# A change to a kernel

A Trainium2 kernel in raw Bass. Each change is traced through the code before it is run; then its result is given, and at the end why.

## The inputs

From the reference program:

~~~python
D_MODEL = 1024
BATCH = 1
SEQ = 256
DEPTH = 2
N_MEM = 256
HEAD_DIM = 64
MIX_WIDTH = D_MODEL
MEM_HEADS = 4
MEM_WIDTH = MEM_HEADS * HEAD_DIM
MAIN_WIDTH = MIX_WIDTH - MEM_WIDTH
SB_HEADS = MAIN_WIDTH // HEAD_DIM
CONV_WIDTH = 3
D_FF = -(-8 * D_MODEL // (3 * 256)) * 256
N_A_LAYERS = DEPTH // 2
N_B_LAYERS = DEPTH - N_A_LAYERS
BLOCK_Q = 128
EPS = 1e-6
CHUNK = 64
N_META = 16
Q_BLOCK = 128
N_MIXERS = 3
NEG_INF = -1e30
REL_BUCKETS = 32
REL_MAX_DIST = 128
REL_HEADS = 16
D_FF_2 = 2816
A_HEADS = 8
A_HD = 64
A_VD = 2 * A_HD
B_HEADS = 16
B_Q_RANK = 256
B_KV_RANK = 256
B_VD = 64
IDX_HEADS = 8
IDX_DIM = 64
TOPK_MAX = 256
C_Q_HEADS = 16
C_KV_HEADS = 2
C_GROUP = C_Q_HEADS // C_KV_HEADS
C_HD = 64
WINDOW = 128
WINDOW_CHUNKS = -(-WINDOW // CHUNK)
C_BEHIND = WINDOW_CHUNKS * CHUNK
_drawn_inputs = setup_inputs
def setup_inputs(seed=0):
    out = dict(first_inputs(seed))
    for name, value in second_inputs(seed + 1).items():
        if name != "x":
            out[name + "_2"] = value
    return out
def setup_inputs(seed=0):
    import zlib
    import numpy as np
    out = dict(_drawn_inputs(seed))
    spreads = {}
    factors = {'kv_norm': 2.742, 'mem_norm': 5.979, 'b_q_norm_2': 8.0}
    for name, (base, spread) in spreads.items():
        noise = np.random.default_rng([zlib.crc32(name.encode()), seed]).standard_normal(out[name].shape)
        drawn = base * np.exp(spread * noise) if base else spread * noise
        out[name] = __import__('jax').numpy.asarray(drawn.astype(out[name].dtype))
    for name, factor in factors.items():
        out[name] = (out[name] * factor).astype(out[name].dtype)
    return out
~~~

## The kernel

This version passes the check below. Parts that the changes do not touch are left out, as marked.

~~~python
from contextlib import ExitStack
import numpy as np
import concourse.bass as bass
from concourse import mybir
F32 = mybir.dt.float32
F32R = mybir.dt.float32r
ACT = mybir.ActivationFunctionType
ALU = mybir.AluOpType
AX = mybir.AxisListType
P = 128
D = 1024
KT = D // P
SEQ = 256
META = 16
TOK = META + SEQ
REAL = slice(META, TOK)
ALL = slice(0, TOK)
F = 2816
FT = F // P
HD = 64
MAIN = 768
MT = MAIN // P
MEM = 256
EPS = 1e-6
HEADS = 16
NEG = -1e30
TAKEN = -3e38
TOPK = 64
SLOT = 3 * KT * P
SPAN = 2 * TOK - 1
KEYS_A = META + P
QA, QB = slice(META, META + P), slice(META + P, TOK)
# ... lines 33 to 38 stand in the diff
           (-2, -2, 2), (-1, -1, 1), (0, 0, 0), (1, 1, 17), (2, 2, 18), (3, 3, 19), (4, 4, 20), (5, 5, 21),
           (6, 6, 22), (7, 7, 23), (8, 11, 24), (12, 15, 25), (16, 22, 26), (23, 31, 27), (32, 45, 28),
           (46, 63, 29), (64, 90, 30), (91, 271, 31)]
G_MIX, G_KV, G_MEM, G_FFN, G_FINAL, G_FFN1, G_LNMIX, G_FFN2 = 0, 16, 24, 32, 48, 56, 72, 88
G_FIRST = G_FFN
G_CONV, G_LATENT, G_BQ = 104, 122, 126
G_REBASE = P
class Stage:
    def __init__(self, name, count, dmas, size):
        self.name, self.count, self.dmas, self.size, self.first = name, count, dmas, size, None
class Chunks:
    def __init__(self, stages):
        self.stages, self.at, self.landed = stages, [], []
        total = [0, 0]
        for st in stages:
            st.first = len(self.at)
            for i in range(st.count):
                g = len(self.at)
                total[g % 2] += 16 * st.dmas if g > 1 else 0
                self.at.append((st, i))
                self.landed.append(total[g % 2])
def plan():
    triple = KT * P * 3
    names = [("mem0", 2, 3, triple), ("conv", MT, 3, triple), ("wo0", 4, 2, 2 * KT * P),
             ("up0", FT, 1, 2 * KT * P), ("down0", KT, 1, F),
             ("mem1", 2, 3, triple), ("stick", MT, 3, triple), ("wo1", 4, 2, 2 * KT * P),
             ("up1", FT, 1, 2 * KT * P), ("down1", KT, 1, F),
             ("up2", FT, 1, 2 * KT * P), ("down2", KT, 1, F),
             ("diff", 8, 3, triple), ("wo2", 4, 2, 2 * KT * P),
             ("up3", FT, 1, 2 * KT * P), ("down3", KT, 1, F),
             ("up4", FT, 1, 2 * KT * P), ("down4", KT, 1, F),
# ... lines 70 to 73 left out
def two_blocks(nc, A, out):
    st, chunks = plan()
    ctx = ExitStack()
    def sb(name, shape, dt=F32, where=ctx):
        return where.enter_context(nc.sbuf_tensor(name, shape, dt))
    def sem(name):
        return ctx.enter_context(nc.semaphore(name))
    with ctx:
# ... lines 82 to 98 left out
        vis = sb("vis", [P, LOGB])
        with ExitStack() as one:
            mg_hi, mg_lo = sb("mg_hi", [P, KT, MEM], F32R, one), sb("mg_lo", [P, KT, MEM], F32R, one)
            kv_hi, kv_lo = sb("kv_hi", [P, KT, SEQ], F32R, one), sb("kv_lo", [P, KT, SEQ], F32R, one)
            rstd_m = sb("rstd_m", [P, MEM], F32, one)
            with ExitStack() as ph:
                act1_both = sb("act1_both", [P, 2, FT, SEQ], F32R, ph)
                pair1 = sb("pair1", [P, 2, 2, SEQ], F32, ph)
                gate1, up1 = pair1[:, 0, :, :], pair1[:, 1, :, :]
            with ExitStack() as ph:
                xin, memin = sb("xin", [P, 2, D], F32, ph), sb("memin", [P, 2, D], F32, ph)
                metain = sb("metain", [META, D], F32, ph)
                vecs, vecs2 = sb("vecs", [P, P], F32, ph), sb("vecs2", [4, P], F32, ph)
            with ExitStack() as ph:
                qkv = sb("qkv", [P, 2, 3, SEQ], F32, ph)
                cu, cy = sb("cu", [P, 2, SEQ + 2], F32, ph), sb("cy", [P, 2, SEQ], F32, ph)
                vn, pm, ptm = sb("vn", [P, 2, P], F32, ph), sb("pm", [P, 4, MEM], F32, ph), sb("ptm", [P, 2, 2 * SEQ], F32, ph)
                nm1, sm1, rs1 = (sb(n, [P, 4], F32, ph) for n in ("nm1", "sm1", "rs1"))
                zm, sl = (sb(n, [P, 2, 384], F32, ph) for n in ("zm", "sl"))
                spl_hi, spl_lo = (sb(n, [P, 2, 384], F32R, ph) for n in ("spl_hi", "spl_lo"))
                tri_r, ones_r = (sb(n, [P, P], F32R, ph) for n in ("tri_r", "ones_r"))
                causal = sb("causal", [P, 384], F32, ph)
                row_sq = sb("row_sq", [P, 2, D], F32, ph)
                row_sums, row_sum = sb("row_sums", [P, 2, 2], F32, ph), sb("row_sum", [P, 2], F32, ph)
                diag = sb("diag", [P, 2, 2, P], F32, ph)
                rbT, brow = sb("rbT", [HEADS, 32], F32, ph), sb("brow", [HEADS, SPAN], F32, ph)
        bias = sb("bias", [P, HEADS, LOG])
        with ExitStack() as ph:
            act2_both = sb("act2_both", [P, 2, FT, TOK], F32R, ph)
            pair2 = sb("pair2", [P, 2, 2, TOK], F32, ph)
# ... lines 129 to 138 stand in the diff
        with ExitStack() as ph:
            kk = sb("kk", [P, 2, TOK], F32, ph)
            kk_hi, kk_lo = sb("kk_hi", [P, 2, TOK], F32R, ph), sb("kk_lo", [P, 2, TOK], F32R, ph)
            cq_hi, cq_lo = sb("cq_hi", [P, 2, SEQ], F32R, ph), sb("cq_lo", [P, 2, SEQ], F32R, ph)
            kid, wi, top = sb("kid", [P, TOK], F32, ph), sb("wi", [P, 2, 8], F32, ph), sb("top", [P, 2, 8], F32, ph)
            rel, score, vb = sb("rel", [P, 2, LOGB], F32, ph), sb("score", [P, LOGB], F32, ph), sb("vb", [P, 3, D], F32, ph)
            lq, rq = sb("lq", [P, 4], F32, ph), sb("rq", [P, 2, 4], F32, ph)
            bpt0, pair_rows = sb("bpt0", [P, SEQ], F32, ph), sb("pair_rows", [2 * META, 2], F32, ph)
            with ExitStack() as sub:
                ck, cks = (sb(n, [P, 2, TOK], F32, sub) for n in ("ck", "cks"))
                qi = sb("qi", [P, 4, SEQ], F32, sub)
                cq, cqs = (sb(n, [P, 2, SEQ], F32, sub) for n in ("cq", "cqs"))
                kd, kds, rck = (sb(n, [P, TOK], F32, sub) for n in ("kd", "kds", "rck"))
                rcq, rkd = sq[:, 0, :], sq[:, 1, :]
                wiT = sb("wiT", [8, SEQ], F32, sub)
                ckn = sb("ckn", [P, 2, TOK], F32, sub)
                ckn_hi, ckn_lo = (sb(n, [P, 2, META + TOK], F32R, sub) for n in ("ckn_hi", "ckn_lo"))
            with ExitStack() as sub:
                qs = sb("qs", [P, 2, 4, SEQ], F32, sub)
                bl = sb("bl", [P, 3, LOGB, 2], F32, sub)
                bnm, bsm, brs = (sb(n, [P, 2, 2, 2], F32, sub) for n in ("bnm", "bsm", "brs"))
                bpt = sb("bpt", [P, 2, 384], F32, sub)
        ot = bias[:, 0:5, :].rearrange("p h c -> p (h c)")[:, 0:2 * D].rearrange("p (t n) -> p t n", n=D)
        gated_sq, gated_ssq = gate1, up1[:, 0, :]
        meta_sq, meta_ssq = up1[:, 1, 0:KT * META], up1[:, 1, KT * META:KT * META + META]
        final_rstd, input_ssq = sq[:, 0, :], sq[:, 1, :]
        bank = ctx.enter_context(nc.psum_tensor("bank", [P, 8, 512], F32))
        scratch = nc.dram_tensor("bias_rows", [HEADS, SPAN], F32, kind="Internal").ap()
        skewed = nc.dram_tensor("bias_copies", [P, HEADS, SPAN], F32, kind="Internal").ap()
        landed = [sem(f"landed{s}") for s in range(2)]
# ... lines 169 to 200 left out
        a_sq, a_sums, a_rms, a_qk, a_vt, a_v = (sem(n) for n in ("a_sq", "a_sums", "a_rms", "a_qk", "a_vt", "a_v"))
        a_logits, a_max, a_exp, a_pd, a_turned, a_pt = (sem(n) for n in ("a_logits", "a_max", "a_exp", "a_pd", "a_turned", "a_pt"))
        a_o, a_osq, a_osum, a_orms, a_oy = (sem(n) for n in ("a_o", "a_osq", "a_osum", "a_orms", "a_oy"))
# ... lines 204 to 212 left out
        padded, a_sq_hi, a_sq_lo = sem("padded"), sem("a_sq_hi"), sem("a_sq_lo")
# ... lines 214 to 307 left out
        def _(sp):
# ... lines 309 to 337 left out
            def pack_squares(c):
                sp.wait_ge(b_sq, rows_squared(c))
                for e, rows in enumerate((slice(0, HD), slice(HD, P))):
                    for piece, source in ((1, rows), (3, slice(HD - rows.start, P - rows.start))):
                        sp.dma_start(qs[rows, c % 2, piece, :], qs[source, c % 2, 2 * e, :]).then_inc(b_rows, 16)
# ... lines 343 to 390 left out
            def load_bias(i):
                for col, q0, rows in ((COL_A, META, P), (COL_B, META + P, P), (COL_M, 0, META)):
                    windows = bass.AP(skewed.tensor, TOK - 1 - q0, [[HEADS * SPAN - 1, rows], [SPAN, HEADS], [1, width(col)]])
                    sp.dma_start(bias[0:rows, bass.ds(2 * i, 2), col], windows[:, bass.ds(2 * i, 2), :]).then_inc(bias_in, 16)
# ... lines 395 to 438 left out
        def _(gp):
            steps = [0]
            def settle(ins):
                steps[0] += 1
                ins.then_inc(g_step, 1)
                gp.wait_ge(g_step, steps[0])
            def split(g, a, b):
                slot, t = g % 2, slice(a, b)
                gp.wait_ge(head_ready, g + 1)
                return gp.tensor_tensor(w_lo[slot][:, t], raw[slot][:, t], w_hi[slot][:, t].bitcast(F32), ALU.subtract)
# ... lines 449 to 498 left out
            def split_uv():
                gp.wait_ge(uv_hi_ready, 1)
                gp.tensor_tensor(uv_lo[:, :, :, :], uv[:, :, :, :], uv_hi[:, :, :, :].bitcast(F32), ALU.subtract).then_inc(uv_ready, 1)
# ... lines 502 to 518 left out
            gp.tensor_tensor(w_lo[1][:, n:2 * n], raw[1][:, n:2 * n], w_hi[1][:, n:2 * n].bitcast(F32),
                             ALU.subtract).then_inc(second_rest[1], 1)
# ... lines 521 to 529 left out
            def feed_forward(f):
                with gp.Fori(0, FT // 2) as i:
                    for s in range(2):
# ... lines 533 to 538 left out
                        gp.tensor_tensor(tile(f.lo, c, f.act_cols), up, tile(f.hi, c, f.act_cols).bitcast(F32),
                                         ALU.subtract).then_inc(act_ready, 1)
# ... lines 541 to 547 left out
            def split_chunks(layer):
                for c in SHARED[layer]:
                    g = st[f"mem{layer}"].first + c
                    gp.wait_ge(rest_ready, g)
                    if layer and c >= 4:
                        t = slice(0, KT * P)
                        gp.wait_ge(stick_head, c - 3)
                        gp.tensor_tensor(w_lo[g % 2][:, t], raw[g % 2][:, t], w_hi[g % 2][:, t].bitcast(F32), ALU.subtract)
                        split(g, KT * P, place(g)[0].size).then_inc(rest_ready, 1)
                    else:
                        split(g, 0, place(g)[0].size).then_inc(rest_ready, 1)
            split_chunks(0)
            sums(2)
            gp.wait_ge(rows_stored, 16)
            feed_forward(ffns[0])
            gp.wait_ge(weights_used, st["mem1"].first)
            gp.tensor_copy(tri_r[:, :], tri[:, :])
            gp.tensor_copy(ones_r[:, :], ones[:, :]).then_inc(stick_consts, 1)
            settle(gp.memset(causal[:, :], 0.0))
            gp.affine_select(out=causal[:, 0:SEQ], in_=causal[:, 0:SEQ], compare_op=ALU.is_gt, fill=NEG, base=0,
                             pattern=[[1, SEQ]], channel_multiplier=-1)
            gp.affine_select(out=causal[:, SEQ:384], in_=causal[:, SEQ:384], compare_op=ALU.is_gt, fill=NEG, base=0,
                             pattern=[[1, P]], channel_multiplier=-1).then_inc(stick_consts, 1)
            split_chunks(1)
            gp.wait_ge(y_ready, 2 * KT)
            gp.memset(bias[:, :, COL_M], 0.0).then_inc(bias_cleared, 1)
            sums(4)
            feed_forward(ffns[1])
            g, n = st["up2"].first + 2, KT * P
            gp.wait_ge(rest_ready, g)
            split(g, n, 3 * n // 2)
            gp.wait_ge(gate_rest, ffns[2].acts + 3)
            split(g, 3 * n // 2, 2 * n).then_inc(rest_ready, 1)
# ... lines 581 to 588 stand in the diff
                split(g, n, 2 * n)
                gp.wait_ge(tile_rest, first_tiles(st["diff"], c))
                split(g, 2 * n, 3 * n).then_inc(rest_ready, 1)
            g = st["wo2"].first + 1
            gp.wait_ge(tile_head, 5)
            gp.tensor_tensor(w_lo[g % 2][:, 0:n], raw[g % 2][:, 0:n], w_hi[g % 2][:, 0:n].bitcast(F32), ALU.subtract).then_inc(wo2_tile, 1)
            sums(8)
            feed_forward(ffns[3])
            for r in range(2):
                gp.dma_start(uv[:, r, :, :], A["b_w_uv_2"][0][:, r * P:(r + 1) * P, :].rearrange("h p n -> p h n")).then_inc(uv_in, 16)
            feed_forward(ffns[4])
            gp.wait_ge(weights_used, st["win"].first + 1)
            gp.memset(bpt0[:, :], 0.0)
            gp.memset(vb[:, 0, :], 0.0).then_inc(padded, 1)
            def add_squares(c):
                gp.wait_ge(drained, st["uq"].first + c + 1)
                gp.tensor_tensor(qs[:, c % 2, 0:4:2, :], qs[:, c % 2, 0:4:2, :], qs[:, c % 2, 1:4:2, :], ALU.add).then_inc(b_sq, 1)
            def add_rows(c):
                gp.wait_ge(b_rows, 64 * (c - PACK_FROM + 1))
                gp.tensor_tensor(qs[:, c % 2, 1, :], qs[:, c % 2, 1, :], qs[:, c % 2, 3, :], ALU.add).then_inc(b_sq, 1)
            gp.wait_ge(i_ckn_hi, 1)
            for e in range(2):
                t = slice(e, 2 * META, 2)
                gp.tensor_tensor(ckn_lo[:, :, t], ckn[:, :, 0:META], ckn_hi[:, :, t].bitcast(F32), ALU.subtract)
            t = slice(2 * META, META + TOK)
            gp.tensor_tensor(ckn_lo[:, :, t], ckn[:, :, REAL], ckn_hi[:, :, t].bitcast(F32), ALU.subtract).then_inc(i_low_keys, 1)
            gp.wait_ge(rest_ready, st["uq"].first + 1)
            split(st["uq"].first + 1, 0, st["uq"].size).then_inc(rest_ready, 1)
            for c in range(2):
                add_squares(c)
# ... lines 619 to 621 left out
            gp.tensor_tensor(kk_lo[:, :, :], kk[:, :, :], kk_hi[:, :, :].bitcast(F32), ALU.subtract).then_inc(i_low_keys, 1)
# ... lines 623 to 640 left out
        def _(act):
            steps = [0]
            def settle(ins):
                steps[0] += 1
                ins.then_inc(a_step, 1)
                act.wait_ge(a_step, steps[0])
# ... lines 647 to 798 left out
            def diff_mixer():
                first = st["diff"].first
                def tiles_head(c, t, signal):
                    g = first + c
                    act.wait_ge(landed[g % 2], chunks.landed[g])
                    act.wait_ge(weights_used, g - 1)
                    act.activation(w_hi[g % 2][:, t], raw[g % 2][:, t], ACT.Copy).then_inc(signal, 1)
                def head_of_output(b):
                    act.wait_ge(a_oy, b + 1)
                    act.activation(y_hi[:, b, :], oy[:, :], ACT.Copy).then_inc(y_hi_ready, 1)
                def output_tile_head(q, signal):
                    g, t = first + 9, slice(q * KT * P, (q + 1) * KT * P)
                    act.wait_ge(landed[g % 2], chunks.landed[g])
                    act.wait_ge(weights_used, g - 1)
                    act.activation(w_hi[g % 2][:, t], raw[g % 2][:, t], ACT.Copy).then_inc(signal, 1)
                def squares(i):
                    act.wait_ge(parts_read, 2 * mixer_order(st["diff"], i) + 2)
                    if i:
                        act.wait_ge(a_sq_lo, i)
                        act.wait_ge(a_sums, i)
                    act.activation(asq[:, :, :], aqkv[:, i % 2, 0:2, :], ACT.Square).then_inc(a_sq, 1)
                for i in range(10):
                    h, b = i - 1, i - 2
                    if 0 <= h < 8:
                        act.wait_ge(a_sums, h + 1)
                        settle(act.activation(qk_norms, qk_norms, ACT.Ln, bias=eps[:, 0:1], scale=1.0 / HD))
                        act.activation(qk_norms, qk_norms, ACT.Exp, scale=-0.5).then_inc(a_rms, 1)
                    if i == 8:
                        output_tile_head(0, tile_head)
                    elif b > 0:
                        head_of_output(b - 1)
                    if 1 <= i < 7:
# ... lines 831 to 838 stand in the diff
                    if 1 <= i < 7:
                        tiles_head(i + 1, slice(KT * P, 3 * KT * P), head_ready)
                    if i == 7:
                        squares(7)
                    if b >= 0:
                        act.wait_ge(a_o, b + 1)
                        act.activation(osq[:, :], bank[:, 5, 0:TOK], ACT.Square).then_inc(a_osq, 1)
                    if 0 <= h < 8:
# ... lines 847 to 854 stand in the diff
                        act.activation(asq_hi[:, :, :], asq[:, :, :], ACT.Copy).then_inc(a_sq_hi, 1)
                    if 0 <= h < 8:
                        act.wait_ge(a_max, h + 1)
                        for t, c in enumerate((COL_A, COL_B, COL_M)):
                            for m in range(2):
                                ins = act.activation(al[:, m, c], al[:, m, c], ACT.Exp, bias=anm[:, t, m:m + 1], accum_out=asm[:, t, m:m + 1])
                        ins.then_inc(a_exp, 1)
                    if b >= 0:
                        act.wait_ge(a_osum, b + 1)
                        settle(act.activation(oln[:, :], bank[:, 3, 0:TOK], ACT.Ln, bias=eps[:, 0:1], scale=1.0 / P))
                        act.activation(oln[:, :], oln[:, :], ACT.Exp, scale=-0.5).then_inc(a_orms, 1)
                    if i == 6:
                        split_ahead(first + 6)
                    if i == 8:
                        tile_ahead(st["wo2"])
                head_of_output(7)
            def values(n):
                act.wait_ge(i_vb, n + 1)
                if n == 0:
                    act.wait_ge(padded, 2)
                    act.wait_ge(rows_paired, 1)
                k, half = width(KEY_TILES[n // 2]), n % 2
                if n < 2:
                    for e in range(2):
                        heads = bank[0:2 * META, VALUE_BANKS[n], :].rearrange("p (h e n) -> p h e n", e=2, n=HD)[:, :, e, :]
                        to = vb[0:2 * META, 0, half * 512:(half + 1) * 512].rearrange("p (h e n) -> p h e n", e=2, n=HD)[:, :, e, :]
                        ins = act.activation(to, heads, ACT.Copy, scale=pair_rows[:, e:e + 1])
                    ins.then_inc(i_vb_out, 1)
                    return
                act.activation(vb[0:k, n // 2, half * 512:(half + 1) * 512], bank[0:k, VALUE_BANKS[n], :], ACT.Copy).then_inc(i_vb_out, 1)
# ... lines 885 to 1120 left out
        def _(v):
            steps = [0]
            def settle(ins):
                steps[0] += 1
                ins.then_inc(v_step, 1)
                v.wait_ge(v_step, steps[0])
            def split(stage, pair, s):
# ... lines 1128 to 1133 left out
                v.tensor_tensor(w_lo[slot][:, 0:n], raw[slot][:, 0:n], w_hi[slot][:, 0:n].bitcast(F32), ALU.subtract).then_inc(rest_ready, 1)
            def split_gate(ups, pair, s):
                slot = (ups.first + s) % 2
                v.wait_ge(gate_head, ups.acts + 2 * pair + s + 1)
                v.tensor_tensor(w_lo[slot][:, GATE], raw[slot][:, GATE], w_hi[slot][:, GATE].bitcast(F32), ALU.subtract).then_inc(gate_rest, 1)
            def split_up(ups, pair, s):
                slot = (ups.first + s) % 2
                v.wait_ge(head_ready, ups.first + 2 * pair + s + 1)
                v.tensor_tensor(w_lo[slot][:, UP], raw[slot][:, UP], w_hi[slot][:, UP].bitcast(F32), ALU.subtract).then_inc(rest_ready, 1)
# ... lines 1143 to 1145 left out
            def prepare(e, d, s, src):
                if prep_targets[e]:
                    v.wait_ge(xg_hi_ready, xg_first[e] + (d // 2 * 2 + 2 if e < 2 else d + 1))
                for t, (hi, lo, gain, cols) in enumerate(prep_targets[e]):
                    ins = v.scalar_tensor_tensor(out=tile(lo, d, cols), in0=src, scalar=column(gains, gain + d),
                                                 in1=tile(hi, d, cols).bitcast(F32), op0=ALU.mult, op1=ALU.subtract)
                    if t == len(prep_targets[e]) - 1:
                        ins.then_inc(xg_ready, 1)
            def tile_ahead(n):
                slot = (outs[n][0].first + 2) % 2
                v.wait_ge(tile_head, (3, 4, 6, 7)[n])
                v.tensor_tensor(w_lo[slot][:, AHEAD], raw[slot][:, 0:KT * P], w_hi[slot][:, AHEAD].bitcast(F32),
                                ALU.subtract).then_inc(tile_rest, 1)
            def first_tile_of(g):
                t = slice(0, KT * P)
                v.wait_ge(diff_head, g - st["diff"].first - 1)
                v.tensor_tensor(w_lo[g % 2][:, t], raw[g % 2][:, t], w_hi[g % 2][:, t].bitcast(F32), ALU.subtract).then_inc(tile_rest, 1)
# ... lines 1163 to 1166 left out
            def split_first_tile(g):
                v.wait_ge(tile_head, g + 1)
                v.tensor_tensor(w_lo[g][:, first_tile], raw[g][:, first_tile], w_hi[g][:, first_tile].bitcast(F32),
                                ALU.subtract).then_inc(tile_rest, 1)
# ... lines 1171 to 1184 left out
            v.tensor_tensor(w_lo[0][:, second_tile_of], raw[0][:, second_tile_of], w_hi[0][:, second_tile_of].bitcast(F32),
                            ALU.subtract).then_inc(second_rest[0], 1)
# ... lines 1187 to 1209 left out
            def lambda_ends():
                v.wait_ge(lam_exp, 1)
                settle(v.tensor_tensor(lam[:, :], edots[:, 0:1], edots[:, 1:2], ALU.subtract))
# ... lines 1213 to 1235 left out
            def stick_chain(u, take):
# ... lines 1237 to 1246 left out
                v.tensor_tensor(spl_lo[:, :, :], soft_tail, spl_hi[:, :, :].bitcast(F32), ALU.subtract).then_inc(s_soft_lo, 1)
                take(1)
                v.wait_ge(s_tails, u + 1)
                v.tensor_tensor(zm[:, :, :], zm[:, :, :], bank[:, 6:8, 0:384], ALU.subtract).then_inc(s_loga, 1)
                take(2)
            def pair_end(y_n, d):
                v.wait_ge(y_hi_ready, y_n + 1)
                v.tensor_tensor(y_lo[:, d, REAL], bank[:, 3, 0:SEQ], y_hi[:, d, REAL].bitcast(F32), ALU.subtract).then_inc(y_ready, 1)
# ... lines 1255 to 1263 left out
            def first_mixers(layer, e):
# ... lines 1265 to 1269 left out
                def take_part(u, p):
                    if u < 2:
                        factor, scale = (rstd_m[:, :], None) if p < 2 else (rstd[:, REAL], HD ** -0.5)
                        take(m, u, p, qkv[:, u % 2, (1, 2, 0)[p], :], bank[:, p, 0:SEQ], factor, scale)
                    elif u < 2 + MT:
                        take(main, u - 2, p, qkv[:, u % 2, p, :], bank[:, p, 0:SEQ], rstd[:, REAL])
                take_part(0, 0)
                take_part(0, 1)
# ... lines 1278 to 1281 left out
                take_part(0, 2)
                if not layer:
                    copy_others()
                for c in range(2 + MT):
                    def next_part(p):
                        take_part(c + 1, p)
# ... lines 1288 to 1293 left out
                        mem_chain(2 * layer + c, next_part, split_next)
                        if not layer:
                            (other_inputs if c == 0 else lambda_ends)()
                        pair_end(y0 + c, 6 + c)
                    elif layer:
                        stick_chain(c - 2, next_part)
                        if c == MT + 1:
                            tile_ahead(1)
                        pair_end(y0 + c, c - 2)
                    else:
                        v.wait_ge(drained, m.first + c + 1)
                        convolve(c - 2)
                        next_part(0)
                        split_next()
                        next_part(1)
                        v.wait_ge(y_hi_ready, y0 + c + 1)
                        v.tensor_tensor(y_lo[:, c - 2, REAL], cy[:, c % 2, :], y_hi[:, c - 2, REAL].bitcast(F32), ALU.subtract).then_inc(y_ready, 1)
                        next_part(2)
                if not layer:
                    tile_ahead(0)
            def diff_mixer():
                stage = st["diff"]
                tiles = tuple(enumerate((COL_A, COL_B, COL_M)))
                v.wait_ge(rstd_ready, 8)
                v.wait_ge(bias_ready, 1)
                def scale_queries_and_keys(h):
                    v.wait_ge(a_rms, h + 1)
                    for m in range(2):
                        ins = v.scalar_tensor_tensor(out=aqkv[:, h % 2, m, :], in0=aqkv[:, h % 2, m, :], scalar=small[:, 1 + m:2 + m],
                                                     in1=qk_norms[:, m, :], op0=ALU.mult, op1=ALU.mult)
                    ins.then_inc(a_qk, 1)
# ... lines 1325 to 1330 stand in the diff
                        if i < 8:
# ... lines 1332 to 1342 stand in the diff
                        elif h == 6:
                            v.wait_ge(rest_ready, stage.first + h + 2)
                            split_ahead(stage.first + h)
                        v.wait_ge(a_logits, h + 1)
                        settle(v.tensor_tensor(al[:, :, :], bank[:, 6:8, 0:LOG], bias[:, h:HEADS:8, :], ALU.add))
                        for t, c in tiles:
                            ins = v.tensor_reduce(anm[:, t, :], al[:, :, c], AX.X, ALU.max, negate=True)
                        ins.then_inc(a_max, 1)
                        if h == 7:
                            rest_of_output(b - 1)
# ... lines 1353 to 1366 stand in the diff
                        for t, c in tiles:
                            ins = v.tensor_scalar(apd[:, c], al[:, 1, c], ars[:, t, 1:2], None, ALU.mult)
                        settle(ins)
                        for t, c in tiles:
                            ins = v.scalar_tensor_tensor(out=apd[:, c], in0=al[:, 0, c], scalar=ars[:, t, 0:1], in1=apd[:, c],
                                                         op0=ALU.mult, op1=ALU.add)
                        ins.then_inc(a_pd, 1)
                    if i == 7:
                        scale_queries_and_keys(7)
                    take_part(2)
                    if i == 9:
                        tile_ahead(2)
                    if b >= 0:
                        v.wait_ge(a_orms, b + 1)
                        v.wait_ge(y_ready, 2 * KT + b)
                        v.scalar_tensor_tensor(out=oy[:, :], in0=bank[:, 5, 0:TOK], scalar=small[:, 0:1], in1=oln[:, :],
                                               op0=ALU.mult, op1=ALU.mult).then_inc(a_oy, 1)
                rest_of_output(7)
            def index():
                win, uqi, uq = st["win"].first, st["uqi"].first, st["uq"].first
                v.wait_ge(rstd_ready, 11)
                v.wait_ge(i_cq_raw, 1)
                v.tensor_tensor(cq[:, :, :], bank[:, 3:5, 0:SEQ], across(rstd[:, REAL], 2), ALU.mult).then_inc(drained, 1)
                v.wait_ge(weights_used, win + 1)
                v.scalar_tensor_tensor(out=wiT[:, :], in0=bank[0:8, 5, REAL], scalar=8 ** -0.5, in1=rstd[0:8, REAL],
                                       op0=ALU.mult, op1=ALU.mult).then_inc(i_w, 1)
                for rows in (0, 32):
                    v.tensor_tensor(kd[rows:rows + 32, :], bank[HD + rows:HD + rows + 32, 5, 0:TOK], rstd[0:32, :], ALU.mult)
                v.tensor_tensor(kd[HD:P, :], bank[HD:P, 5, 0:TOK], rstd[HD:P, :], ALU.mult).then_inc(i_kid, 1)
                split_ahead(win)
# ... lines 1397 to 1402 left out
                v.tensor_tensor(cq_lo[:, :, :], cq[:, :, :], cq_hi[:, :, :].bitcast(F32), ALU.subtract).then_inc(i_cq_ready, 1)
# ... lines 1404 to 1439 left out
            def pick_mixer():
# ... lines 1441 to 1444 left out
                def low_queries(c):
                    hi, lo = late_queries(c)
                    v.wait_ge(drained, first + c + 1)
                    v.tensor_tensor(lo, banks[:, :, P:SEQ], hi.bitcast(F32), ALU.subtract).then_inc(b_q_lo, 1)
# ... lines 1449 to 1469 left out
                for i in range(1, 12):
# ... lines 1471 to 1474 left out
                    if i >= 4:
                        v.wait_ge(y_hi_ready, 3 * KT + i - 3)
                        v.tensor_tensor(y_lo[:, i - 4, REAL], bank[:, 2, HD:HD + SEQ], y_hi[:, i - 4, REAL].bitcast(F32),
                                        ALU.subtract).then_inc(y_ready, 1)
# ... lines 1479 to 1491 left out
            def second_tile(n):
# ... lines 1493 to 1495 left out
                v.tensor_tensor(w_lo[g % 2][:, t], raw[g % 2][:, t], w_hi[g % 2][:, t].bitcast(F32), ALU.subtract).then_inc(rest_ready, 1)
# ... lines 1497 to 1524 left out
            def feed_forward(f, before_last=None):
# ... lines 1526 to 1544 left out
                def split_halves():
                    slot, half = downs.first % 2, F // 2
                    for q, (there, count, signal) in enumerate(((half_head, f.n + 1, half_rest), (head_ready, downs.first + 1, rest_ready))):
                        t = slice(q * half, (q + 1) * half)
                        v.wait_ge(there, count)
                        v.tensor_tensor(w_lo[slot][:, t], raw[slot][:, t], w_hi[slot][:, t].bitcast(F32), ALU.subtract).then_inc(signal, 1)
# ... lines 1551 to 1592 left out
                if e == 5:
                    v.wait_ge(meta_hi, 1)
                    for d in range(KT):
                        v.scalar_tensor_tensor(out=xg_lo[:, d, 0:META], in0=x[:, d, 0:META], scalar=column(gains, G_FFN1 + d),
                                               in1=xg_hi[:, d, 0:META].bitcast(F32), op0=ALU.mult, op1=ALU.subtract)
# ... lines 1598 to 1640 left out
        def _(pe):
# ... lines 1642 to 1678 left out
            def turn(to, src, rows=P):
                return pe.transpose(out=to, in_=src, identity=ident[0:rows, 0:rows])
            pe.wait_ge(ident_ready, 1)
            def fill(n):
                for _ in range(n):
                    turn(bank[:, 6, 0:P], ident[:, :])
            fill(13)
            def turn_inputs(n, src):
                for t in range(2):
                    ins = turn(input_tile(n)[:, t * P:(t + 1) * P], src[:, t, n % KT * P:(n % KT + 1) * P])
                if n % 2:
                    ins.then_inc(turned, 1)
            for half in range(2):
# ... lines 1692 to 1694 left out
                if half == 0:
                    fill(2)
                    pe.wait_ge(vec_first, 48)
                    turn(bank[:, 7, 0:G_FIRST], vecs[0:G_FIRST, :], G_FIRST).then_inc(vecs_turned, 1)
# ... lines 1699 to 1713 left out
            def other_inputs():
                pe.wait_ge(vec_in, 16 * 14)
                pe.wait_ge(x_copied, 2)
                turn(bank[:, 6, 0:P], vecs[:, :])
                turn(bank[:, 6, P:P + 3], vecs2[0:3, :], 3).then_inc(vecs_turned, 1)
                pe.wait_ge(meta_in, 16)
                for d in range(KT):
                    ins = turn(bank[:, 5, d * META:(d + 1) * META], metain[:, d * P:(d + 1) * P], META)
# ... lines 1722 to 1724 left out
            def turn_values(g, q):
                pe.wait_ge(drained, g + 1)
                for t in range(2):
                    ins = turn(bank[:, 6, t * P:(t + 1) * P], qkv[:, q, 2, t * P:(t + 1) * P])
                ins.then_inc(v_turned, 1)
            def mem_steps(u, g, q, mixer, y_n):
# ... lines 1731 to 1737 left out
                def turn_probs():
                    pe.wait_ge(m_probs, u + 1)
                    pe.wait_ge(v_ready, attends("mem", u) + 1)
                    for e in range(2):
                        for t in range(2):
                            for k in range(2):
                                ins = turn(bank[:, 6 + e, k * SEQ + t * P:k * SEQ + (t + 1) * P],
# ... lines 1745 to 1875 left out
                        else:
                            early(layer, p, range(EARLY if p == 2 else EARLY + 1))
                        if u == 0 and layer and p == 0:
                            stats(e)
                        if u == 0 and not layer:
                            (x_turned, lambda: row_stats(1), other_inputs)[p]()
                        if steps[p + 1] and (u, p) != (1, 1):
                            steps[p + 1]()
                    if u < 2:
                        steps = mem_steps(2 * layer + u, g, u % 2, mixer_order(m, u), n)
                    else:
                        steps = stick_steps(u - 2, g, u % 2, mixer_order(main, u - 2), n) if layer and u < 2 + MT else [None] * 4
            def diff_steps(h):
                q = h % 2
                def sums():
                    if h:
                        pe.wait_ge(a_max, h)
                    else:
                        pe.wait_ge(padded, 1)
                    if h == 7:
                        pe.wait_ge(a_sq, 8)
                        for m in range(2):
                            ins = mm(bank[:, 6 + m, 0:TOK], lhsT=halves[:, :], rhs=asq[:, m, :], start=True, stop=True)
                        ins.then_inc(a_sums, 1)
                        return
                    pe.wait_ge(a_sq_lo, h + 1)
                    for m in range(2):
                        mm(bank[:, 6 + m, 0:TOK], lhsT=halves_r[:, :], rhs=asq_hi[:, m, :], start=True, stop=False)
                        ins = mm(bank[:, 6 + m, 0:TOK], lhsT=halves_r[:, :], rhs=asq_lo[:, m, :], start=False, stop=True)
                    ins.then_inc(a_sums, 1)
# ... lines 1906 to 1912 stand in the diff
                def logits():
                    pe.wait_ge(a_qk, h + 1)
                    for col, queries in ((COL_A, QA), (COL_B, QB), (COL_M, slice(0, P))):
                        for m in range(2):
                            ins = mm(bank[:, 6 + m, col], lhsT=aqkv[half(m), q, 0, queries], rhs=aqkv[half(m), q, 1, 0:width(col)],
                                     start=True, stop=True)
# ... lines 1919 to 1940 stand in the diff
                return sums, turn_values, logits, turn_probs, outputs, out_sums
            def diff_mixer():
                stage, steps = st["diff"], [diff_steps(h) for h in range(8)]
                for i in range(8):
                    def part(p, tiles=range(KT)):
                        mixer_part(stage, i, p, xg, ALL, operand(7) if i == 0 and p == 0 else None, tiles)
                        if i == 0 and p == 0:
                            stats(7)
                    sums, turn_values, logits, _, _, _ = steps[i - 1] if i else [None] * 6
                    _, _, _, turn_probs, outputs, out_sums = steps[i - 2] if i > 1 else [None] * 6
                    for step in (lambda: part(0), sums, lambda: part(1), turn_probs,
                                 lambda: part(2, range(4)), logits, turn_values, outputs, lambda: part(2, range(4, KT)), out_sums):
                        if step:
                            step()
                sums, turn_values, logits, turn_probs, outputs, out_sums = steps[7]
                early(2, 0, range(5))
                sums()
                early(2, 1, range(5))
                steps[6][3]()
                logits()
                turn_values()
                steps[6][4]()
                early(2, 2, range(5))
                steps[6][5]()
                for p in range(3):
                    early(2, p, range(5, EARLY))
                early(2, 3, range(4))
                turn_probs()
                early(2, 3, range(4, EARLY))
                outputs()
# ... lines 1971 to 1976 left out
            def index():
# ... lines 1978 to 1994 left out
                for t in range(2):
                    ins = turn(bank[:, 7, t * 8:(t + 1) * 8], wiT[:, t * P:(t + 1) * P], 8)
# ... lines 1997 to 2060 left out
            def pick_steps(c):
# ... lines 2062 to 2101 left out
                def turn_probs():
# ... lines 2103 to 2107 left out
                    for e in range(2):
                        for i, a in enumerate((META, KEYS_A + META, KEYS_A + META + P)):
                            turn(bank[:, 5 + e, i * P:(i + 1) * P], bl[:, c % 3, a:a + P, e])
                    for i, a in enumerate((0, KEYS_A)):
                        ins = turn(bank[0:2 * META, 7, i * P:(i + 1) * P], bl[:, c % 3, a:a + META, :].rearrange("p m e -> p (m e)"))
# ... lines 2113 to 2344 left out
            def output(n):
                for i, d in enumerate(range(KT - LAST, KT) if n else range(KT - LAST)):
                    pe.wait_ge(drained, ffns[5].downs.first + d + 1)
                    for t in range(2):
                        ins = turn(turned_output(n, t)[:, i * P:(i + 1) * P], x[:, d, META + t * P:META + (t + 1) * P])
# ... lines 2350 to 2365 left out
~~~

## The check

Each version is built for the chip and then run in the instruction-level simulator with its race detector on. The run must end, and the outputs must be finite and agree with the reference within bounds. A version can fail by a data race, a semaphore race, a deadlock, NaN or inf, wrong values, a read of memory that it has not written, or a refusal by the build. The simulator fills memory that was never written with NaN and refuses most reads of bytes that still belong to an earlier tile.

## Change 1, to the kernel above

~~~diff
--- before.py
+++ after.py
@@ -33,6 +33,7 @@
 COL_A, COL_B, COL_M = slice(0, KEYS_A), slice(KEYS_A, KEYS_A + TOK), slice(KEYS_A + TOK, KEYS_A + TOK + META)
 LOG = KEYS_A + TOK + META
 LOGB = KEYS_A + TOK
+STACK = [slice(32 * r, 32 * r + META) for r in range(3)]
 KEY_TILES = (slice(0, META), QA, QB)
 BUCKETS = [(-271, -91, 15), (-90, -64, 14), (-63, -46, 13), (-45, -32, 12), (-31, -23, 11), (-22, -16, 10),
            (-15, -12, 9), (-11, -8, 8), (-7, -7, 7), (-6, -6, 6), (-5, -5, 5), (-4, -4, 4), (-3, -3, 3),
@@ -129,10 +130,10 @@
             gate2, up2 = pair2[:, 0, :, :], pair2[:, 1, :, :]
         with ExitStack() as ph:
             aqkv = sb("aqkv", [P, 2, 3, TOK], F32, ph)
-            asq, avn = sb("asq", [P, 2, TOK], F32, ph), sb("avn", [P, 3, P], F32, ph)
+            asq, avn = sb("asq", [P, 2, TOK], F32, ph), sb("avn", [P, 2, P], F32, ph)
             al, apd = sb("al", [P, 2, LOG], F32, ph), sb("apd", [P, LOG], F32, ph)
             anm, asm, ars = (sb(n, [P, 3, 2], F32, ph) for n in ("anm", "asm", "ars"))
-            apt, apt0 = sb("apt", [P, 384], F32, ph), sb("apt0", [P, TOK], F32, ph)
+            apt, apt0, avn0 = sb("apt", [P, 384], F32, ph), sb("apt0", [P, TOK], F32R, ph), sb("avn0", [P, P], F32R, ph)
             osq, oln, oy = (sb(n, [P, TOK], F32, ph) for n in ("osq", "oln", "oy"))
             asq_hi, asq_lo = (sb(n, [P, 2, TOK], F32R, ph) for n in ("asq_hi", "asq_lo"))
             halves_r = sb("halves_r", [P, P], F32R, ph)
@@ -581,8 +582,9 @@
             feed_forward(ffns[2])
             gp.wait_ge(weights_used, st["diff"].first)
             gp.tensor_copy(halves_r[:, :], halves[:, :])
-            gp.memset(apt0[:, :], 0.0)
-            gp.memset(avn[:, 0, :], 0.0).then_inc(padded, 1)
+            settle(gp.memset(apt[:, 0:TOK], 0.0))
+            gp.tensor_copy(apt0[:, :], apt[:, 0:TOK])
+            gp.tensor_copy(avn0[:, :], apt[:, 0:P]).then_inc(padded, 1)
             for c in range(2, 8):
                 g, n = st["diff"].first + c, KT * P
                 gp.wait_ge(rest_ready, g)
@@ -831,8 +833,9 @@
                         tiles_head(i + 1, slice(0, KT * P), diff_head)
                     if b >= 0:
                         act.wait_ge(a_turned, b + 1)
-                        act.activation(apt[:, :], bank[:, 3, 0:384], ACT.Copy)
-                        act.activation(apt0[0:META, :], bank[0:META, 4, 0:TOK], ACT.Copy).then_inc(a_pt, 1)
+                        act.activation(apt0[STACK[0], :], bank[0:META, 4, 0:TOK], ACT.Copy).then_inc(a_pt, 1)
+                        act.activation(apt0[STACK[2], :], bank[0:META, 4, 0:TOK], ACT.Copy)
+                        act.activation(apt[:, :], bank[:, 3, 0:384], ACT.Copy).then_inc(a_pt, 1)
                     if i == 8:
                         head_of_output(b - 1)
                         output_tile_head(1, head_ready)
@@ -847,8 +850,9 @@
                         act.wait_ge(a_vt, h + 1)
                         if not h:
                             act.wait_ge(padded, 1)
-                        act.activation(avn[0:META, 0, :], bank[0:META, 4, 0:P], ACT.Copy)
-                        act.activation(avn[:, 1:3, :], bank[:, 4, P:3 * P].rearrange("p (a b) -> p a b", b=P), ACT.Copy).then_inc(a_v, 1)
+                        for rows in STACK[0:2]:
+                            act.activation(avn0[rows, :], bank[0:META, 4, 0:P], ACT.Copy)
+                        act.activation(avn[:, :, :], bank[:, 4, P:3 * P].rearrange("p (a b) -> p a b", b=P), ACT.Copy).then_inc(a_v, 1)
                     if i < 7:
                         squares(i)
                         act.wait_ge(a_sq, i + 1)
@@ -1325,6 +1329,12 @@
                 def rest_of_output(b):
                     v.wait_ge(y_hi_ready, 2 * KT + b + 1)
                     v.tensor_tensor(y_lo[:, b, :], oy[:, :], y_hi[:, b, :].bitcast(F32), ALU.subtract).then_inc(y_ready, 1)
+                def low_probs(b):
+                    v.wait_ge(a_pt, 3 * b + 1)
+                    v.tensor_tensor(apt0[STACK[1], :], bank[0:META, 4, 0:TOK], apt0[STACK[0], :].bitcast(F32), ALU.subtract).then_inc(a_pt, 1)
+                def low_values(h):
+                    v.wait_ge(a_v, 2 * h + 1)
+                    v.tensor_tensor(avn0[STACK[2], :], bank[0:META, 4, 0:P], avn0[STACK[0], :].bitcast(F32), ALU.subtract).then_inc(a_v, 1)
                 for i in range(10):
                     h, b = i - 1, i - 2
                     def take_part(p):
@@ -1332,11 +1342,10 @@
                             take(stage, i, p, aqkv[:, i % 2, p, :], bank[:, p, 0:TOK], rstd[:, :])
                     if 0 <= h < 7:
                         scale_queries_and_keys(h)
-                    if b > 0 and i != 8:
-                        rest_of_output(b - 1)
                     take_part(0)
-                    if i == 7:
-                        take_part(1)
+                    take_part(1)
+                    if b >= 0:
+                        low_probs(b)
                     if 0 <= h < 8:
                         if h < 6:
                             first_tile_of(stage.first + h + 2)
@@ -1353,14 +1362,15 @@
                             g, t = st["wo2"].first + 1, slice(KT * P, 2 * KT * P)
                             v.wait_ge(head_ready, g + 1)
                             v.tensor_tensor(w_lo[g % 2][:, t], raw[g % 2][:, t], w_hi[g % 2][:, t].bitcast(F32), ALU.subtract).then_inc(rest_ready, 1)
-                    if i != 7:
-                        take_part(1)
+                    if b > 0 and i != 8:
+                        rest_of_output(b - 1)
                     if i < 7:
                         if i:
                             v.wait_ge(a_sums, i)
                         v.wait_ge(a_sq_hi, i + 1)
                         v.tensor_tensor(asq_lo[:, :, :], asq[:, :, :], asq_hi[:, :, :].bitcast(F32), ALU.subtract).then_inc(a_sq_lo, 1)
                     if 0 <= h < 8:
+                        low_values(h)
                         v.wait_ge(a_exp, h + 1)
                         settle(v.reciprocal(ars[:, :, :], asm[:, :, :]))
                         settle(v.tensor_scalar(ars[:, :, 1], ars[:, :, 1], lam[:, 0:1], None, ALU.mult))
@@ -1906,7 +1916,7 @@
                 def turn_values():
                     pe.wait_ge(drained, st["diff"].first + h + 1)
                     if h:
-                        pe.wait_ge(a_pt, h)
+                        pe.wait_ge(a_pt, 3 * h)
                     for t, keys in enumerate(KEY_TILES):
                         ins = turn(bank[0:width(keys), 4, t * P:(t + 1) * P], aqkv[:, q, 2, keys])
                     ins.then_inc(a_vt, 1)
@@ -1919,22 +1929,22 @@
                     ins.then_inc(a_logits, 1)
                 def turn_probs():
                     pe.wait_ge(a_pd, h + 1)
-                    pe.wait_ge(a_v, h + 1)
+                    pe.wait_ge(a_v, 2 * (h + 1))
                     if h:
                         pe.wait_ge(a_orms, h)
                     for i, c in enumerate((META, KEYS_A + META, KEYS_A + META + P)):
                         turn(bank[:, 3, i * P:(i + 1) * P], apd[:, c:c + P])
-                    turn(bank[0:META, 4, 0:META], apd[0:META, COL_M], META)
+                    turn(bank[0:META, 4, 0:P], apd[:, COL_M])
                     for i, c in enumerate((0, KEYS_A)):
                         ins = turn(bank[0:META, 4, META + i * P:META + (i + 1) * P], apd[:, c:c + META])
                     ins.then_inc(a_turned, 1)
                 def outputs():
-                    pe.wait_ge(a_pt, h + 1)
+                    pe.wait_ge(a_pt, 3 * (h + 1))
                     if h:
                         pe.wait_ge(a_oy, h)
-                    mm(bank[:, 5, 0:TOK], lhsT=avn[:, 0, :], rhs=apt0[:, :], start=True, stop=False)
-                    mm(bank[:, 5, META:TOK], lhsT=avn[:, 1, :], rhs=apt[:, 0:SEQ], start=False, stop=False)
-                    mm(bank[:, 5, META + P:TOK], lhsT=avn[:, 2, :], rhs=apt[:, SEQ:384], start=False, stop=True).then_inc(a_o, 1)
+                    mm(bank[:, 5, 0:TOK], lhsT=avn0[:, :], rhs=apt0[:, :], start=True, stop=False)
+                    mm(bank[:, 5, META:TOK], lhsT=avn[:, 0, :], rhs=apt[:, 0:SEQ], start=False, stop=False)
+                    mm(bank[:, 5, META + P:TOK], lhsT=avn[:, 1, :], rhs=apt[:, SEQ:384], start=False, stop=True).then_inc(a_o, 1)
                 def out_sums():
                     pe.wait_ge(a_osq, h + 1)
                     mm(bank[:, 3, 0:TOK], lhsT=ones[:, :], rhs=osq[:, :], start=True, stop=True).then_inc(a_osum, 1)
~~~

### Trace

1. The hunks in order.
- H1: adds `STACK`, partitions 0:16, 32:48, 64:80.
- H2: `avn` shrinks to [P, 2, P]; `apt0` becomes F32R; new F32R `avn0` [P, P]. The byte total is unchanged.
- H3: GpSimd zeroes `apt[:, 0:TOK]`, then copies it into `apt0` and `avn0`, and increments `padded`.
- H4: ScalarE copies bank 4 into `apt0` rows STACK[0] and STACK[2], then bank 3 into `apt`; `a_pt` gets 2.
- H5: ScalarE copies bank 4 into `avn0` rows STACK[0], STACK[1], then into `avn`; `a_v` gets 1.
- H6: new VectorE `low_probs` (bank 4, `a_pt` +1) and `low_values` (bank 4, `a_v` +1).
- H7: `take_part(1)` moves up, `low_probs(b)` is called, `rest_of_output` leaves.
- H8: `rest_of_output(b - 1)` returns after `a_max`; `low_values(h)` is called.
- H9: `turn_values` waits `a_pt >= 3 * h`.
- H10: `turn_probs` waits `a_v >= 2 * (h + 1)`, its first transpose widens to `0:P`; `outputs` waits `3 * (h + 1)` and uses `avn0`.

2. H3. `settle` orders the memset before both copies. Both copies keep their partitions. ScalarE waits `padded >= 1` at h = 0 before writing `avn0`; its first writes of `apt0` and `apt` come one trip later on the same queue. The second copy carries the increment and each core handles the same partitions in both copies, so the zeros land first.

3. Counts. `a_pt` gains 2 from ScalarE and 1 from VectorE per head: 3, 6, ..., 24. `outputs` waits 3, ..., 24 and `turn_values(h)` waits 0, ..., 21, all full totals. `a_v` gains 1 + 1 per head: 2, ..., 16, matching `turn_probs`. `low_values(0)` waits 1 and `low_values(7)` waits 15; VectorE's own increment follows its wait, so only ScalarE's can meet it. These totals agree.

4. Is `a_pt >= 3 * b + 1` ambiguous? For b = 0 the value is 1. ScalarE's first copy raises it 0 to 1. VectorE's increment comes after the wait. ScalarE's second increment is on a later instruction of the same queue, which the Trainium skill's page "PSUM — Partial Sum Buffer" states is strict FIFO. The wait is therefore met by the first copy. For b = 7 the value 22 follows 21 the same way. The order of the two later increments is free, but the next waiter wants 3 * (b + 1), which needs both.

5. Who touches bank 4 after `a_turned`? ScalarE, trip i = 2, b = 0:
- S1: `act.activation(apt0[STACK[0], :], bank[0:META, 4, 0:TOK], ACT.Copy).then_inc(a_pt, 1)`
- S2: `act.activation(apt0[STACK[2], :], bank[0:META, 4, 0:TOK], ACT.Copy)`
- S3: the copy of `bank[:, 3, 0:384]`, with the second increment.

VectorE: `v.wait_ge(a_pt, 3 * b + 1)`, then `v.tensor_tensor(apt0[STACK[1], :], bank[0:META, 4, 0:TOK], ...)`. The wait releases when S1 completes. S2 has no increment and VectorE waits on nothing that follows S2. So the VectorE read and S2 both address bank 4, partitions 0 to 15, columns 0 to 271, quadrant 0, with no order between them.

6. Does an earlier VectorE wait cover S2? Before `low_probs(0)` stand `scale_queries_and_keys(1)`, waiting `a_rms >= 2`, which ScalarE raises earlier in trip 2 than S1, and `take_part(0)`, `take_part(1)`, which follow TensorE parts issued before `turn_probs`. The body of `take` is left out. TensorE's printed order is part(0), sums, part(1), turn_probs, so parts 0 and 1 of trip 2 precede `a_turned` = 1, and S2 follows it. Nothing tied to those parts reaches S2. In the other direction, S2 waits on nothing VectorE raises after `low_probs`.

7. Is read against read a fault? The same PSUM page states that two engines on one bank and 32-partition quadrant at once raise a collision error, ScalarE read with VectorE read included, and that colliding readers mostly get wrong data. Both accesses are reads of bank 4, quadrant 0. The missing order is in the program on every schedule and for every b from 0 to 7. This is a PSUM bank conflict, first met at i = 2.

8. `low_values`, the parallel case. `a_v` is raised on the last of ScalarE's three reads of bank 4, so `a_v >= 2 * h + 1` puts VectorE behind all of them on the FIFO queue. The next TensorE write to bank 4, `turn_probs(h)`, waits for 2 * (h + 1), which includes VectorE's read. Here the placement of the increment closes what step 5 leaves open.

9. The widened transpose. `turn(bank[0:META, 4, 0:P], apd[:, COL_M])` has input [128, 16] and output [16, 128]. VectorE writes `apd[:, c]` on all 128 partitions for COL_M, so the input is written. Columns 16 to 127 are overwritten by the next transpose at `META:META + P` = 16:144; the PSUM page states that matmuls complete in program order. Columns 0:16 keep the old meaning.

10. The product. Rows 0:16 give hi values times hi probabilities, rows 32:48 hi values times low probabilities, rows 64:80 low values times hi probabilities; other rows are zero on both sides. `avn[:, 0]` and `avn[:, 1]` hold the old slots 1 and 2. Only the low-times-low term is dropped. The accumulation group now mixes an F32R matmul with F32 ones; the Trainium skill does not say whether that is refused, and `mm` is left out. Each new VectorE instruction has one PSUM and one SBUF input, which is legal.

11. Overwrites across heads. `avn0` for head h + 1 is written after `a_vt >= h + 2`. TensorE's trip i issues `turn_values(i - 1)` before `outputs(i - 2)`. With h + 1 = i - 1, `outputs(h)` is `outputs(i - 2)`, so it is issued after that `turn_values`. At trip 2, `turn_values(1)` raises `a_vt` to 2, and `outputs(0)` then reads `avn0` and `avn` of head 0 while ScalarE may refill them. ScalarE's trip 2 has `act.wait_ge(a_o, b + 1)` with b = 0 ahead of the copy, which closes this. `low_values(1)` sits behind that through `a_v >= 3`. `apt0` of head b + 1 follows `a_turned`, after ScalarE passed `a_o >= b + 1`.

12. Moved VectorE work. `take_part(1)` now precedes `a_max`. TensorE's `sums(h)` waits `a_max >= h`, raised in the previous trip, so part(1) is reachable. `low_probs(b)` needs `a_pd >= b + 1`, `a_v` and `a_orms >= b` from earlier trips. `rest_of_output(b - 1)` needs `head_of_output(b - 1)`, which precedes S1 for i other than 8. At i = 8 it follows S3 and VectorE calls it after `a_max`, as printed. No cycle appears in the printed lines. `oy` is still guarded by `v.wait_ge(y_ready, 2 * KT + b)`.

13. Weighing. Counts, zero fill, values and liveness hold on the printed lines. The one open fault is step 5: S2 and `low_probs` read bank 4, quadrant 0, from two engines with no semaphore between them, first for b = 0. A refusal of the F32R mix is possible but unsupported by any printed line. The forecast is a PSUM bank conflict reported as a data race.

Verdict before the run: it fails with a data race (chance of passing: 20 in 100).

### Result

The version failed with a data race.

~~~text
PsumBankConflict: PSUM bank conflict (core 0): DVE READ(bank) and the earlier Activation READ(bank) both use PSUM bank 4, partitions 0-31, and nothing orders them: the earlier instruction is Activation instruction #612 and engine DVE is only synchronized with Activation instructions through #611.
Prior Instruction I-2772 : ACT Activation out=[dt.float32r@apt0_set+17408:[[272, 16], [1, 272]]] in=[dt.float32@bank_set+2048:[[4096, 16], [1, 272]], 0, 1, 0] func=ActivationFunctionType.Copy 
Current Instruction I-5088 : DVE TensorTensor wait:S[a_pt]>=1 out=[dt.float32r@apt0_set+8704:[[272, 16], [1, 272]]] in=[dt.float32@bank_set+2048:[[4096, 16], [1, 272]], dt.float32@apt0_set:[[272, 16], [1, 272]]] op=AluOpType.subtract  update:S[a_pt]++1
~~~

## Trying a fix

Step 5 found it: ACT #612, I-2772, is the `STACK[2]` copy (float32r offset 17408 = 64 * 272); `a_pt >= 1` covers only #611, before DVE I-5088. Signalling after both bank-4 copies suffices, without another wait. Step 8's `low_values` is already so placed.

~~~diff
--- before.py
+++ after.py
@@ -834,6 +834,6 @@
                     if b >= 0:
                         act.wait_ge(a_turned, b + 1)
+                        act.activation(apt0[STACK[2], :], bank[0:META, 4, 0:TOK], ACT.Copy)
                         act.activation(apt0[STACK[0], :], bank[0:META, 4, 0:TOK], ACT.Copy).then_inc(a_pt, 1)
-                        act.activation(apt0[STACK[2], :], bank[0:META, 4, 0:TOK], ACT.Copy)
                         act.activation(apt[:, :], bank[:, 3, 0:384], ACT.Copy).then_inc(a_pt, 1)
                     if i == 8:
~~~

With the two copies exchanged, the first `a_pt` increment of each head follows both ScalarE reads of bank 4, so `low_probs` is ordered behind them for every head. Totals stay 3 per head, the `apt` copy touches bank 3, and space is unchanged. No wait is added and none stands between the two exchanged copies, so no new cycle arises. The remaining risk is a later fault that this stop hid, such as the F32R matmul in an F32 accumulation group; a pass is likely. Chance of passing: 84 in 100.

The patched version passed the check.

The pass confirms that the exchange cures the fault: `low_probs` now follows both ScalarE reads of bank 4, with no wait added and the counts kept. The F32R matmul in the F32 group, named as a risk, also passed; the patched version was not run on a chip.

## Why change 1 failed

The rule, from the Trainium skill's page "PSUM — Partial Sum Buffer" and from the message: two engines must not access one bank and quadrant unordered, read against read included. By that page a chip raises a collision error and the readers mostly get wrong data when the accesses overlap. In the kernel before the change the `apt0` copy was the only printed read of bank 4 between `a_turned` and TensorE's next write there, and `turn_values` waited on its increment.

The trace in hindsight. The forecast was right. Steps 5 and 7 decided it: they named the pair of reads and the rule that the message reports. Step 1 has a slip in H10 that changes nothing: the transpose that widens is the first of `turn_probs` into bank 4, after three into bank 3. Step 6 rested partly on the left-out body of `take`, and the F32R doubt in step 10 on the left-out `mm`; the message confirms that nothing covers S2. The failing version got past the build and the patched version keeps the mixed F32R and F32 group, so that doubt is settled for the build and the simulator; on a chip it is not run. The trace named no second fault, and the run of the patched version showed none.

To carry over. When a change adds a second engine reading a PSUM bank and quadrant that another engine also reads, check that every access of the one engine there is ordered before or after every access of the other. Where a wait gives that order, the increment it counts must sit on or after the last of the accesses that have to come first. Reads against reads need this order too.
